# A change to a kernel

A Trainium2 kernel in raw Bass. Each change is traced through the code before it is run; then its result is given, and at the end why.

## The inputs

From the reference program:

~~~python
D_MODEL = 1024
BATCH = 1
SEQ = 128
DEPTH = 2
DEC_BATCH = 1
DEC_SEQ = 256
PAST_LEN = 128
GRID_W = 64
N_HEADS_A = 8
N_KV_A = 2
HD_A = 64
Q_BLOCK = 128
ROPE_THETA = 10000.0
N_HEADS_B = 4
DK_B = 64
DV_B = 128
GK_RANK = 16
GK_NORMALIZER = 16.0
GLA_CHUNK = 64
N_HEADS_C = 8
HD_C = 64
W_LORA = 64
A_LORA = 64
G_LORA = 128
GN_EPS = 64e-5
NORM_EPS = 1e-6
WIDTH_A = N_HEADS_A * HD_A
KV_A = N_KV_A * HD_A
WIDTH_BK = N_HEADS_B * DK_B
WIDTH_BV = N_HEADS_B * DV_B
WIDTH_C = N_HEADS_C * HD_C
N_BRANCH = 3
D_FF = ((8 * D_MODEL + 3 * 256 - 1) // (3 * 256)) * 256
OFF_QA = 0
OFF_KA = OFF_QA + WIDTH_A
OFF_VA = OFF_KA + KV_A
OFF_QB = OFF_VA + KV_A
OFF_KB = OFF_QB + WIDTH_BK
OFF_VB = OFF_KB + WIDTH_BK
OFF_GB = OFF_VB + WIDTH_BV
OFF_GKF = OFF_GB + WIDTH_BV
OFF_GKB = OFF_GKF + GK_RANK
OFF_C = OFF_GKB + GK_RANK
C_COLS = 3 * WIDTH_C + 2 * W_LORA + 2 * A_LORA + G_LORA
OFF_GATE = OFF_C + C_COLS
N_IN = OFF_GATE + N_BRANCH * D_MODEL
C_R = 0
C_K = C_R + WIDTH_C
~~~

The reference program's inputs, by name, type and shape:

~~~text
x_prompt: float32 [1, 128, 1024]
x_sample: float32 [1, 256, 1024]
cache_k: float32 [1, 2, 128, 2, 64]
cache_v: float32 [1, 2, 128, 2, 64]
state_gla: float32 [1, 2, 2, 4, 64, 128]
state_rwkv: float32 [1, 2, 2, 8, 64, 64]
c: float32 [1, 1024]
c_ctx: float32 [1024]
w_ada: float32 [2, 1024, 6144]
b_ada: float32 [2, 6144]
g_mix: float32 [2, 1024]
g_ffn: float32 [2, 1024]
w_in: float32 [2, 1024, 7328]
q_gain: float32 [2, 64]
k_gain: float32 [2, 64]
gk_w2: float32 [2, 2, 16, 256]
gk_b: float32 [2, 2, 256]
gla_gain: float32 [2, 128]
mu_c: float32 [2, 1920]
w0: float32 [2, 2, 512]
w2: float32 [2, 2, 64, 512]
a0: float32 [2, 2, 512]
a2: float32 [2, 2, 64, 512]
g2: float32 [2, 128, 512]
k_k: float32 [2, 512]
k_a: float32 [2, 512]
r_k: float32 [2, 8, 64]
lnx_w: float32 [2, 512]
lnx_b: float32 [2, 512]
w_po_a: float32 [2, 512, 1024]
w_po_b: float32 [2, 512, 1024]
w_po_c: float32 [2, 512, 1024]
w_out: float32 [2, 1024, 1024]
w_ffn_in: float32 [2, 1024, 5632]
w_ffn_out: float32 [2, 2816, 1024]
~~~

## The kernel

This version passes the check below. Parts that the changes do not touch are left out, as marked.

~~~python
import concourse.bass as bass
from concourse import mybir
from contextlib import ExitStack
import numpy as np
D = 1024
KD = D // 128
C = 3
CH = 128
T = C * CH
L = 2
NH_A, HD = 8, 64
DFF = 2816
# ... lines 13 to 26 left out
NCONST = _at
# ... lines 28 to 82 left out
def step_kernel(nc, x_prompt, x_sample, cache_k, cache_v, state_gla, state_rwkv, c, c_ctx,
# ... lines 84 to 90 left out
    with ExitStack() as ctx:
# ... lines 92 to 208 left out
        h0 = take(512, 8, 64)
# ... lines 210 to 234 left out
        psum_ready = sem("psum_ready")
# ... lines 236 to 254 left out
        PER = {}
        items, fills, place, finished = [], [], {}, []
        def filled(*tag):
            return place[tag][1] + 1
        def bank(*tag):
            side, n = place[tag]
            return banks[6 + n % 2] if side else banks[n % 6]
        def emptied(*tag):
            side, n = place[tag]
            row = fills if side else items
            key = row[n][0]
            return (fill_freed if side else freed)[key], sum(1 for k, _ in row[:n + 1] if k == key)
        def told(name, l, k=1):
            return l * PER.get(name, 0) + k
        def counting(key):
            counts, last, at = {}, [], [0]
            def tick(sm, name):
                counts[name] = counts.get(name, 0) + 1
                last[:] = [sm, counts[name]]
                return sm, 1
            def step():
                return tick(steps[key], "step")
            def tells(name):
                return tick(S[name], name)
            def empties(*tag):
                side = place[tag][0]
                sm, name = (fill_freed[key], "fills") if side else (freed[key], "empties")
                got = tick(sm, name)
                assert emptied(*tag)[1] == counts[name], (key, tag)
                return got
            def before(*tag):
                upto = finished.index(tag)
                while at[0] < upto:
                    at[0] += 1
                    t = finished[at[0] - 1]
                    if place.get(t, (0,))[0] and fills[place[t][1]][0] == key:
                        yield t
            return step, tells, empties, lambda: last, before
        PER.update(zeroed=0, strips_clear=0, squares=8, rstd=2, padded=2, ffo_half=8, normed=16, h_hi=24, h_lo=24, src_hi=1, src_lo=1, mg_hi=8, mg_lo=8, ff_hi=NF, ff_lo=NF,
                   att_squares=1, att_rstd=5, att_normed=5, att_keys=1, att_queries=1, att_max=24, att_probs=24,
                   gla_abs=1, gla_log=1, gla_beta=1, gla_exps=1, gla_scaled=1, gla_x=14, gla_xe=14,
                   gla_z=14, gla_far=FAR - 1, gla_near_v=1, gla_near_a=1, gla_osq=4, gla_rstd=4, rw_lora=1, rw_kksq=4, rw_kkr=4,
                   rw_logs=8, rw_exps=8, rw_terms=8, rw_empty=1, rw_cc=4, rw_off=4, rw_w=4, rw_inv=4, rw_zt=4, rw_zc=4, rw_zn=4, rw_h=8, rw_q=8, rw_keys=8, rw_kd=8, rw_factors=8, rw_bonus=4,
                   rw_ysq=4, rw_yr=4, shifted=15, branch_merged=16)
        NROWS = 17
        NPHASE = 5
        def barrier(eng, who, l, k):
            eng.drain().then_inc(phase[who], 1)
# ... lines 303 to 309 stand in the diff
            ada = [("ada", l, 8 + j) for j in range(16)]
            if k == 1:
                return [ada[0]] + [w for c in range(4) for w in (gate_of(0, 2 * c), gate_of(0, 2 * c + 1), ada[1 + c])]
            if k == 2:
# ... lines 314 to 327 stand in the diff
        def chunk(work):
            if work[0] == "ada":
                return work[1], "ada", work[2]
            kind, l, br, j = work
            return (l, "gate", 4 * br + j // 2) if kind == "gate" else (l, "po", 2 * br + j // 4)
        order = [(0, "ada", j) for j in range(8)]
        for l in range(layers):
            order += [(l, "in", j) for j in range(9)] + [(l, "gk", 0)] + [(l, "inc", j) for j in range(8)]
            for k in (1, 2, 3, 4):
                for work in side_plan(l, k):
                    if chunk(work) not in order:
                        order.append(chunk(work))
            order += [(l, "gate", 9 + j) for j in range(3)] + [(l, "po", 4), (l, "po", 5)]
            order += [(l, "out", j) for j in range(4)]
            later = [chunk(work) for work in next_ada(l)]
            order += later[0:1]
            for j in range(NF):
                order += [(l, "ffi", j)]
                if j % 2 and later and j // 2 < 7:
                    order += [later[j // 2 + 1]]
            order += [(l, "ffo", j) for j in range(16)]
        splits = [(l, name, j) for l, name, j in order
                  if name in ("in", "gk", "inc", "out", "ffi", "ffo") or name == "gate" and j >= 9 or name == "po" and j >= 4]
        def shaped(s, name, j):
            if name in ("ada", "in", "gate", "out"):
                return s.rearrange("p (k n) -> p k n", k=8)
            if name == "inc":
                return s[:, 0:1024 if j == 7 else 2048].rearrange("p (k n) -> p k n", k=8)
            if name == "gk":
                return s[:, 0:256].rearrange("p (k n) -> p k n", k=8)
            if name == "po":
                return s.rearrange("p (k n) -> p k n", k=4)
            if name == "ffi":
                return s.rearrange("p (k n) -> p k n", k=8)
            return s[:, 0:11 * 128].rearrange("p (k n) -> p k n", k=11)
        def weights(l, name, j):
            return shaped(ring[:, order.index((l, name, j)) % NSLOT, :], name, j)
        def source(l, name, j):
            win = w_in[l].rearrange("(k p) n -> p k n", p=128)
            if name == "ada":
                return w_ada[l].rearrange("(k p) n -> p k n", p=128)[:, :, 256 * j:256 * j + 256]
            if name in ("in", "inc", "gate"):
                at = {"in": 0, "inc": OFF_C, "gate": OFF_GATE}[name] + 256 * j
                return win[:, :, at:at + (128 if (name, j) == ("inc", 7) else 256)]
            if name == "gk":
                return win[:, :, OFF_GK:OFF_C]
            if name == "po":
                w = (w_po_a, w_po_b, w_po_c)[j // 2][l].rearrange("(k p) n -> p k n", p=128)
# ... lines 376 to 417 left out
        def _(pe):
# ... lines 419 to 421 left out
            def item(key, *tag):
                items.append((key, tag))
                place[tag] = 0, len(items) - 1
                finished.append(tag)
# ... lines 426 to 429 left out
            def fill_item(key, *tag):
                fills.append((key, tag))
# ... lines 432 to 480 left out
            def proj(l, chunk, tags, right, ready=None, width=128):
# ... lines 482 to 484 left out
                for i, (key, tag) in enumerate(tags):
# ... lines 486 to 488 left out
                    outs.append((b[0:width, 0:T], w_hi[:, :, cols], w_lo[:, :, cols]))
# ... lines 490 to 498 left out
            def turn_mod(l, j):
                pe.wait_ge(*emptied("ada", l, j))
# ... lines 501 to 505 left out
                finished.append(("modT", l, j))
            def side_steps(plan):
                rows = []
                for n, work in enumerate(plan):
                    kind, l, j = work[0], work[1], work[-1]
                    last_of_chunk = all(chunk(later) != chunk(work) for later in plan[n + 1:])
# ... lines 512 to 515 left out
                    if kind == "ada":
# ... lines 517 to 531 left out
                    finished.append(work)
                    if last_of_chunk:
                        fill_used(*chunk(work))
                    if kind == "ada":
                        rows.append(work[1:])
# ... lines 537 to 542 left out
            def fill(n):
                for _ in range(n):
                    next(side[0], None)
            def finish(l, k):
                for _ in side[0]:
                    pass
                finished.append(("phase", l, k))
            pe.wait_ge(*emptied("cond"))
            pe.wait_ge(S["strips_clear"], 1)
            side[0] = side_steps([("ada", 0, j) for j in range(8)])
            fill(2)
# ... lines 554 to 561 left out
            fill(2)
            for l in range(layers):
# ... lines 564 to 577 left out
                fill(3)
# ... lines 579 to 610 left out
                fill(3)
# ... lines 612 to 627 left out
                for pair in range(NPAIR + 3):
# ... lines 629 to 637 left out
                    fill(3 if pair % 3 == 0 else 2)
# ... lines 639 to 659 left out
                def near_blocks(kind, l, n, keys, queries):
                    pair = []
                    for f in range(2):
                        pe.wait_ge(*room())
                        pair.append(item("V", kind, l, n, f))
# ... lines 665 to 673 left out
                fill(4)
# ... lines 675 to 685 left out
                fill(6)
# ... lines 687 to 706 left out
                for n in range(2 * LEVELS):
                    fill(1)
# ... lines 709 to 713 left out
                    while len(far) < 4:
                        pe.wait_ge(*room())
                        far.append(item("A", "far", l, len(far)))
                    finished.append(("level", l, n))
# ... lines 718 to 734 left out
                for hh in range(4):
                    pe.wait_ge(*room())
                    outs_b.append(item("V", "ob", l, hh))
# ... lines 738 to 755 left out
                def loras(g):
                    hp, d = groups[g]
                    for name, w, src in (("wl", 1, 12), ("al", 2, 13)):
# ... lines 759 to 766 left out
                def grams(n):
# ... lines 768 to 770 left out
                    for d in range(2):
                        pe.wait_ge(*room())
                        pair.append(item("V", "NG", l, n, d))
# ... lines 774 to 799 left out
                def factor(n, d):
                    i = n % 2
                    pe.wait_ge(S["rw_factors"], told("rw_factors", l, 2 * n + 2))
                    for j in range(2):
                        pair = []
                        for h in range(2):
                            pe.wait_ge(*room())
                            pair.append(item("V", "MT", l, n, d, j, h))
# ... lines 808 to 814 left out
                def turned_factor(n, d):
# ... lines 816 to 818 left out
                    for h in range(2):
                        pe.wait_ge(*room())
                        pair.append(item("A", "BK", l, n, d, h))
# ... lines 822 to 855 left out
                def crossed(kind, key, n, rows, cols, left, right):
                    pair = []
                    for d in range(2):
                        pe.wait_ge(*room())
                        pair.append(item(key, kind, l, n, d))
# ... lines 861 to 947 left out
                steps = iter(FILLS)
                loras(1)
                fill(next(steps))
                loras(2)
                fill(next(steps))
                grams(0)
                fill(next(steps))
                pe.wait_ge(rwkv_in, 16 * (l + 1))
                pe.wait_ge(*room())
                b = item("V", "s0T", l)
# ... lines 958 to 961 left out
                fill(next(steps))
                grams(1)
                loras(4)
                fill(next(steps))
# ... lines 966 to 977 left out
                for n in range(4):
                    if n:
                        for d in range(2):
                            factor(n, d)
                            turned_factor(n, d)
                            fill(next(steps))
                        read(n)
                    fill(next(steps))
                    turned_values(n)
                    transitions(n)
                    fill(next(steps))
                    sources(n)
                    if n == 3:
                        for hp in range(4):
                            gated(hp)
                    fill(next(steps))
                    scan_step(n, 0)
                    if n < 3:
                        squares_of_blocks(n + 1)
                    if n == 3:
                        for hp in range(4):
                            bonus(hp)
                    fill(next(steps))
                    scan_step(n, 1)
                    if n < 3:
                        cubes_of_blocks(n + 1)
                    if n == 3:
                        for hp in range(3):
                            head_mean(hp)
                    if n < 2:
                        loras(2 * n + 5)
                    fill(next(steps))
                    scan_step(n, 2)
                    if n < 3:
                        sums_of_blocks(n + 1)
                    if n == 3:
                        for hp in range(3):
                            head_var(hp)
                    fill(next(steps))
                    outputs(n)
                    if n < 3:
                        whole_blocks(n + 1)
                    fill(next(steps))
                    if n < 3:
                        turned(n + 1)
                        values(n + 1)
                        turned_keys(n + 1)
                    if n == 0:
                        loras(6)
                    fill(next(steps))
                    if n < 2:
                        grams(n + 2)
                for d in range(2):
                    pe.wait_ge(*emptied("H", l, 3, 0, d))
                    pe.wait_ge(*room())
                    b = item("A", "sout", l, d)
                    for hp in range(4):
# ... lines 1035 to 1040 stand in the diff
                side[0] = side_steps(side_plan(l, 4))
                finish(l, 4)
                for j in range(1, 4):
                    proj(l, ("gate", 8 + j), [("A", ("gate2", l, 2 * j + i)) for i in range(2)], h_parts, ("h", l, 8) if j == 1 else None)
                pe.wait_ge(S["src_lo"], told("src_lo", l, 1))
                for j in range(2):
                    proj(l, ("po", 4 + j), [("V", ("po2", l, 4 * j + i)) for i in range(4)], (tiles(src_hi, 4), tiles(src_lo, 4)))
                for j in range(4):
                    proj(l, ("out", j), [("V", ("out", l, 2 * j + i)) for i in range(2)], (tiles(mg_hi, KD), tiles(mg_lo, KD)),
                         ("mg", l, 0) if j == 0 else None)
                norm_sum(l, 1)
                side[0] = side_steps(next_ada(l)) if next_ada(l) else iter(())
                fill(1)
                for j in range(NF):
                    proj(l, ("ffi", j), [("AV"[i], ("ffi", l, j, i)) for i in range(2)], h_parts, ("h", l, 16) if j == 0 else None)
                    if j % 2:
                        fill(1)
                for j in range(8):
                    pe.wait_ge(*room())
                    b = item("V", "ffo", l, j)
                    for half in range(2):
                        w_hi, w_lo, count = split(l, "ffo", 2 * j + half)
                        pe.wait_ge(S["w_lo"], count)
                        for k in range(11):
                            n = 11 * half + k
                            if j == 0:
                                pe.wait_ge(S["ff_lo"], told("ff_lo", l, n + 1))
                            pe.matmul(b[:, 0:T], w_hi[:, k, :], ff_hi[n], start=n == 0, stop=False)
                            pe.matmul(b[:, 0:T], w_hi[:, k, :], ff_lo[n], start=False, stop=False)
                            ins = pe.matmul(b[:, 0:T], w_lo[:, k, :], ff_hi[n], start=False, stop=n == NF - 1)
                        if half == 0:
                            ins.then_inc(S["ffo_half"], 1)
                    ins.then_inc(psum_ready, 1)
                    used(l, "ffo", 2 * j)
                    place_free[splits.index((l, "ffo", 2 * j))] = S["ffo_half"], told("ffo_half", l, j + 1)
                    used(l, "ffo", 2 * j + 1)
                if l + 1 < layers:
                    norm_sum(l + 1, 0)
                barrier(pe, "pe", l, 4)
            for cc in range(C):
                for q in range(2):
                    pe.wait_ge(*room())
                    b = item("AV"[q], "yT", cc, q)
                    for i in range(4):
                        ins = turn(b[:, 128 * i:128 * i + 128], x[:, 4 * q + i, CH * cc:CH * cc + CH])
                    ins.then_inc(psum_ready, 1)
        @block.sync
        def _(sp):
# ... lines 1089 to 1108 left out
        def _(gp):
# ... lines 1110 to 1117 left out
            for l in range(layers):
# ... lines 1119 to 1161 left out
                def off_blocks(n):
                    gp.wait_ge(S["rw_cc"], told("rw_cc", l, n + 1))
                    blocks12 = Nt[n % 2].rearrange("p d c (b q) -> p (d c) b q", b=4)
                    later = K("later").unsqueeze(1).unsqueeze(3).to_broadcast([128, 12, 4, 16])
                    gp.tensor_tensor(blocks12, blocks12, later, mult).then_inc(*tells("rw_off"))
                def substitution(n):
                    gp.wait_ge(S["rw_w"], told("rw_w", l, n + 1))
                    flat = W.rearrange("p j a i -> p (j a i)")
                    for a in range(2):
                        gp.memset(flat[:, 16 * a:512:33], 1.0).then_inc(*step())
                    for i in range(1, 15):
                        more = 15 - i
                        t = term[:, 0:2 * more * i].rearrange("p (j a k) -> p j a k", j=more, a=2)
                        gp.tensor_tensor(t, W[:, i + 1:16, :, i:i + 1].to_broadcast([128, more, 2, i]),
                                         W[:, i, :, 0:i].unsqueeze(1).to_broadcast([128, more, 2, i]), mult).then_inc(*step())
                        gp.wait_ge(*last())
                        gp.tensor_tensor(W[:, i + 1:16, :, 0:i], W[:, i + 1:16, :, 0:i], t, add).then_inc(*(step() if i < 14 else tells("rw_inv")))
                        if i < 14:
                            gp.wait_ge(*last())
                def own_blocks(n):
                    gp.wait_ge(S["rw_zc"], told("rw_zc", l, n + 1))
                    if n % 2:
                        gp.wait_ge(S["rw_bonus"], told("rw_bonus", l, n + 1))
                    for d in range(2):
                        if d:
                            gp.wait_ge(*emptied("QQ", l, n, 0))
                        z = Zc[:, 6 * d:6 * d + 6, :].unsqueeze(2).to_broadcast([128, 6, 4, 16])
                        own16 = K("own16").unsqueeze(1).unsqueeze(3).to_broadcast([128, 6, 4, 16])
                        ins = gp.tensor_tensor(Zn[n % 2][d].rearrange("p c (b q) -> p c b q", b=4), z, own16, mult)
                        if d == 0:
                            ins.then_inc(*step())
                    ins.then_inc(*tells("rw_zn"))
                def factors(g):
                    hp, d = groups[g]
                    i = hp % 2
                    c6 = lambda ap: ap.rearrange("p (c q) -> p c q", c=6)
                    at, bt = ar[i][d], BT[i][d]
                    gp.wait_ge(S["rw_kd"], told("rw_kd", l, g + 1))
                    gp.tensor_tensor(kdp[i][d], kdp[i][d], pc[:, 4 + hp, :], mult).then_inc(*step())
                    gp.wait_ge(*last())
                    gp.wait_ge(S["rw_terms"], told("rw_terms", l, g + 1))
                    gp.tensor_tensor(bt[:, :, 1, :], bt[:, :, 1, :], c6(kdp[i][d]), mult).then_inc(*step())
                    if d == 1:
                        gp.tensor_tensor(kdp[i][0], kdp[i][0], kdp[i][1], add).then_inc(*step())
                    gp.tensor_tensor(at[:, :, 1, :], at[:, :, 1, :], c6(pc[:, hp, :]), mult).then_inc(*tells("rw_factors"))
                def bonus_rows(hp):
                    both = kdp[hp % 2][0]
                    gp.wait_ge(S["rw_factors"], told("rw_factors", l, 2 * hp + 2))
# ... lines 1210 to 1222 stand in the diff
                bonus_rows(1)
                own_blocks(1)
                factors(4)
                factors(5)
                off_blocks(2)
                substitution(2)
                own_blocks(2)
                factors(6)
                factors(7)
                off_blocks(3)
                substitution(3)
                bonus_rows(2)
                bonus_rows(3)
                own_blocks(3)
                gp.wait_ge(*emptied("sout", l, 1))
                gp.dma_start(new_rwkv[0, l].rearrange("d n i j -> i (d n) j"),
                             gate[0:64, 4:7, :].rearrange("p a b -> p (a b)")[:, 0:1024].rearrange("p (n j) -> p n j", n=16)).then_inc(outs, 16)
                gp.wait_ge(outs, 64 * l + 64)
                barrier(gp, "pool", l, 3)
                gp.dma_start(x[:, :, :], x_kept).then_inc(x_back, 16)
                if l < layers - 1:
                    gp.dma_start(cst[:, RELOAD], const[:, RELOAD]).then_inc(consts_back, 16)
                    gp.wait_ge(consts_back, 16 * (l + 1))
                barrier(gp, "pool", l, 4)
            for cc, dst in enumerate((y_prompt[0], y_sample[0, 0:CH], y_sample[0, CH:2 * CH])):
                for q in range(2):
                    gp.wait_ge(*emptied("yT", cc, q))
                    gp.dma_start(dst[:, 512 * q:512 * q + 512], h[:, :, :].rearrange("p a b -> p (a b)")[:, D * cc + 512 * q:D * cc + 512 * q + 512]).then_inc(outs, 16)
            gp.wait_ge(outs, 64 * layers + 96)
        @block.scalar
        def _(act):
            step, tells, empties, last, before = counting("A")
            A = act.activation
            told_ada = []
            def side_work(*tag):
                for t in before(*tag):
                    if t[0] == "ada":
                        l, j = t[1:]
                        if len(told_ada) >= 2:
                            act.wait_ge(fill_ready, filled("modT", *told_ada[-2]))
                        told_ada.append((l, j))
                        act.wait_ge(fill_ready, filled(*t))
                        A(modrow[:, j % 2, :], bank(*t)[:, 0:256], ACT.Copy).then_inc(*empties(*t))
                        continue
                    kind, l, br, j = t
                    if br == 0:
                        place = mg[:, j, :]
                    elif br == 1:
                        place = gtmp[:, j % 2, :]
                        if j >= 2:
                            act.wait_ge(S["branch_merged"], told("branch_merged", l, j - 1))
                    else:
                        place = last_gates[j]
                        act.wait_ge(fill_ready, filled("po", l, 1, 7))
                    act.wait_ge(fill_ready, filled(*t))
                    A(place, bank(*t)[:, 0:T], ACT.Tanh, scale=0.5).then_inc(*empties(*t))
# ... lines 1279 to 1324 left out
            for l in range(layers):
# ... lines 1326 to 1438 left out
                A(pc[:, 14, :], pc[:, 14, :], ACT.Tanh, scale=0.5).then_inc(*step())
                A(pc[:, 12, :], pc[:, 12, :], ACT.Tanh).then_inc(*step())
                act.wait_ge(*last())
                A(pc[:, 14, :], pc[:, 14, :], ACT.Copy, bias=0.5, scale=0.5).then_inc(*tells("rw_lora"))
                act.wait_ge(S["gla_beta"], told("gla_beta", l, 1))
                A(edT, tot, ACT.Exp, scale=1.0 / 16).then_inc(*step())
                A(qe[:, 0:2, :], be[:, 0:2, :], ACT.Exp, scale=1.0 / 16).then_inc(*step())
                A(qe[:, 2:4, :], qe[:, 2:4, :], ACT.Exp, scale=1.0 / 16).then_inc(*step())
                A(ke[:, 0:2, :], ke[:, 0:2, :], ACT.Exp, scale=1.0 / 16).then_inc(*step())
                A(ke[:, 2:4, :], be[:, 2:4, :], ACT.Exp, scale=-1.0 / 16).then_inc(*tells("gla_exps"))
                act.wait_ge(*last())
                for hp in range(4):
                    A(kkn[hp], kkn[hp], ACT.Exp, scale=-0.5).then_inc(*tells("rw_kkr"))
                for m in range(4):
                    side_work("khT", l, m)
                    act.wait_ge(psum_ready, filled("khT", l, m))
                    b = bank("khT", l, m)
                    A(kht[:, m, :], b[:, 0:256], ACT.Copy).then_inc(*empties("khT", l, m))
                for n in range(2 * LEVELS):
                    act.wait_ge(S["gla_x"], told("gla_x", l, n + 1))
                    A(xl[n % 2], xl[n % 2], ACT.Exp, scale=1.0 / 16).then_inc(*tells("gla_xe"))
                    if n < FAR:
                        side_work("level", l, n)
                        continue
                    if n < FAR + 2:
                        for a in (2 * (n - FAR), 2 * (n - FAR) + 1):
                            act.wait_ge(psum_ready, filled("far", l, a))
                            A(att[:, a, :], bank("far", l, a)[:, 0:T], ACT.Copy).then_inc(*empties("far", l, a))
                    side_work("att", l, n, 0)
                act.wait_ge(*last())
                for f in range(2):
                    act.wait_ge(*emptied("att", l, 2 * LEVELS - 1, f))
                for q in (2, 3):
                    ins = A(near_part(q), diag[32 * q:32 * q + 32, :, :, :].rearrange("p f b q -> p (f b) q"), ACT.Copy)
                    ins.then_inc(*(step() if q == 2 else tells("gla_near_a")))
                for hh in range(4):
                    act.wait_ge(*emptied("ob", l, hh))
                    A(lg[:, hh, :], pb[:, 4 + hh, :], ACT.Square).then_inc(*tells("gla_osq"))
                for hh in range(4):
                    side_work("obms", l, hh)
                    act.wait_ge(psum_ready, filled("obms", l, hh))
                    b = bank("obms", l, hh)
                    A(zz[:, hh, :], b[:, 0:T], ACT.Ln, bias=eps[:, 0:1], scale=1.0 / 128).then_inc(*empties("obms", l, hh))
                act.wait_ge(*last())
                for hh in range(4):
                    A(zz[:, hh, :], zz[:, hh, :], ACT.Exp, scale=-0.5).then_inc(*tells("gla_rstd"))
                side_work("phase", l, 2)
# ... lines 1486 to 1494 stand in the diff
                    act.wait_ge(*last())
                    A(sg, sg, ACT.Copy, bias=0.5, scale=0.5).then_inc(*empties("wl", l, g))
                    side_work("al", l, g)
                    act.wait_ge(psum_ready, filled("al", l, g))
                    b = bank("al", l, g)
                    A(aa, b[:, 0:T], ACT.Tanh, bias=P(l, "a0", 4 * d + hp), scale=0.5).then_inc(*empties("al", l, g))
                def rates(g):
                    hp, d = groups[g]
                    act.wait_ge(*emptied("al", l, g))
                    if hp > 1:
                        act.wait_ge(S["rw_bonus"], told("rw_bonus", l, hp - 1))
                    A(kdp[hp % 2][d], aa, ACT.Identity, bias=oka[:, hp:hp + 1], scale=P(l, "k_a", hp)).then_inc(*tells("rw_kd"))
                def exps(g):
                    hp, d = groups[g]
                    i = hp % 2
                    act.wait_ge(S["rw_logs"], told("rw_logs", l, g + 1))
                    sums, dist, dist_own = marks if g in (1, 3) else (Gs, Ds, Dx)
                    G6, D6, Dx6 = (t.rearrange("p (c q) -> p c q", c=6) for t in (sums, dist, dist_own))
                    if g >= 4:
                        act.wait_ge(*emptied("RT", l, hp - 2, 1))
                    A(es[i][d][:, d, :], G6[:, :, 31], ACT.Exp, scale=-C0).then_inc(*step())
                    A(es[i][d][:, 1 - d, :], D6[:, :, 63], ACT.Exp, scale=-C0).then_inc(*step())
                    A(ar[i][d][:, :, 0, :], (Dx6, D6)[d], ACT.Exp, scale=(-C0, C0)[d]).then_inc(*step())
                    A(ar[i][d][:, :, 1, :], (D6, Dx6)[d], ACT.Exp, scale=(-C0, C0)[d]).then_inc(*step())
                    A(BT[i][d][:, :, 1, :], (D6, Dx6)[d], ACT.Exp, scale=(C0, -C0)[d]).then_inc(*tells("rw_exps"))
                def factor(n, d):
                    for h in range(2):
                        side_work("BK", l, n, d, h)
                        act.wait_ge(psum_ready, filled("BK", l, n, d, h))
                        b = bank("BK", l, n, d, h)
                        A(BK[:, d, h, :, :].rearrange("p c q -> p (c q)"), b[:, 0:T], ACT.Copy).then_inc(*empties("BK", l, n, d, h))
                def values(n):
                    for swap in range(2):
                        side_work("VT", l, n, swap)
                        act.wait_ge(psum_ready, filled("VT", l, n, swap))
                        b = bank("VT", l, n, swap)
                        v = b[:, 0:T].rearrange("p (m q) -> p m q", m=3)
                        for d in range(2):
                            for h in range(2):
                                half = 1 - h ^ d
                                ins = A(Q[hr[half], d, h, half ^ swap:6:2, :], v[hr[half], :, 64 * h:64 * h + 64], ACT.Copy)
                                if d + h < 2:
                                    ins.then_inc(*step())
                        ins.then_inc(*empties("VT", l, n, swap))
                def copied(kind, out, n, d):
                    side_work(kind, l, n, d)
                    act.wait_ge(psum_ready, filled(kind, l, n, d))
# ... lines 1542 to 1696 left out
        def _(dve):
            step, tells, empties, last, before = counting("V")
            tt, ts, stt, cp = dve.tensor_tensor, dve.tensor_scalar, dve.scalar_tensor_tensor, dve.tensor_copy
            def side_work(*tag):
                for t in before(*tag):
                    l, j = t[1], t[-1]
                    dve.wait_ge(fill_ready, filled(*t))
                    b = bank(*t)
                    if t[0] == "modT":
                        bias = par[:, l, ROW["b_ada"] + 2 * j:ROW["b_ada"] + 2 * j + 2].unsqueeze(2).to_broadcast([128, 2, 2])
                        strips = b[:, 0:256].rearrange("p (a s c) -> p a c s", a=2, s=4)[:, :, 0:2, :]
                        dve.tensor_reduce(modsum[:, j % 2, :, :], strips, AX.X, add).then_inc(*empties(*t))
                        dve.wait_ge(*last())
                        tt(mod[:, l, 2 * j:2 * j + 2, :], modsum[:, j % 2, :, :], bias, add).then_inc(*step())
                        continue
                    dve.wait_ge(*emptied("gate", *t[1:]))
                    if t[2] == 0:
                        stt(out=mg[:, j, :], in0=mg[:, j, :], scalar=1.0, in1=b[:, 0:T], op0=add, op1=mult).then_inc(*empties(*t))
                    else:
                        stt(out=gtmp[:, j % 2, :], in0=gtmp[:, j % 2, :], scalar=1.0, in1=b[:, 0:T], op0=add, op1=mult).then_inc(*empties(*t))
                        dve.wait_ge(*last())
                        tt(mg[:, j, :], mg[:, j, :], gtmp[:, j % 2, :], add).then_inc(*tells("branch_merged"))
# ... lines 1719 to 1765 left out
            def parameters(l):
# ... lines 1767 to 1769 left out
                cp(par[:, l, :], b[:, 0:128]).then_inc(*empties("par", l))
            parameters(0)
            dve.wait_ge(*last())
            for k in range(1, KD, 2):
# ... lines 1774 to 1776 left out
                cp(x[:, k, :], b[:, 0:T]).then_inc(*empties("xT", k))
            parameters(1)
            dve.wait_ge(*last())
            for l in range(layers):
# ... lines 1781 to 1837 left out
                for g in range(2):
# ... lines 1839 to 1841 left out
                    cp(kd[:, g, 0:128], b[:, 0:128]).then_inc(*step())
# ... lines 1843 to 1854 left out
                for pair in range(NPAIR + 3):
# ... lines 1856 to 1865 left out
                    if pair >= 5 and (pair - 5) % 3 == 0:
# ... lines 1867 to 1870 left out
                        cp(pa[:, p, :], b[:, 0:T]).then_inc(*empties("oa", l, p))
# ... lines 1872 to 1899 left out
                cp(tot, be.rearrange("p a (c q) -> p a c q", c=C)[:, :, :, CH - 1]).then_inc(*step())
# ... lines 1901 to 1917 left out
                for m, (cc, d) in enumerate(combos):
# ... lines 1919 to 1921 left out
                    if m < 2:
                        cp(sfin[:, d, :, :].rearrange("p a b -> p (a b)"), b[:, 0:256]).then_inc(*empties("kv", l, m))
# ... lines 1924 to 1960 left out
                for q in (0, 1):
                    ins = cp(near_part(q), diag[32 * q:32 * q + 32, :, :, :].rearrange("p f b q -> p (f b) q"))
                    ins.then_inc(*(step() if q == 0 else tells("gla_near_v")))
                for hh in range(4):
# ... lines 1965 to 1967 left out
                    cp(pb[:, 4 + hh, :], b[:, 0:T]).then_inc(*empties("ob", l, hh))
# ... lines 1969 to 1980 left out
                def logs(g):
                    sums, dist, dist_own = marks if g in (1, 3) else (Gs, Ds, Dx)
                    side_work("wl", l, g)
                    dve.wait_ge(*emptied("wl", l, g))
# ... lines 1985 to 1994 left out
                def terms(g):
# ... lines 1996 to 2006 left out
                    cp(ee[hp % 3][d][:, ends], es1[:, ends]).then_inc(*tells("rw_terms"))
# ... lines 2008 to 2072 left out
                def whole_blocks(n):
                    for d in range(2):
                        cp(ZZs[n % 2][:, d, :, :], taken("FF", n, d)).then_inc(*empties("FF", l, n, d))
                def factor(n, d):
                    i, hp = n % 2, n
                    for j in range(2):
                        for h in range(2):
                            side_work("MT", l, n, d, j, h)
                            dve.wait_ge(psum_ready, filled("MT", l, n, d, j, h))
                            b = bank("MT", l, n, d, j, h)
                            tt(MMt[:, d, h, 3 * j:3 * j + 3, :], c3(b[:, 0:T]), over(seen[:, d, :], 3), mult).then_inc(*empties("MT", l, n, d, j, h))
                    if d:
                        for e in range(2):
                            c = scanned(e, 0)[1]
                            ts(HS[:, e, c, :], h0[:, 4 * e + hp, :], es[i][e][:, 0, c:c + 1], None, mult).then_inc(*tells("rw_h"))
                def bonus(hp):
                    side_work("bonus", l, hp)
                    dve.wait_ge(psum_ready, filled("bonus", l, hp))
                    b = bank("bonus", l, hp)
                    tt(pc[:, k_ + hp, :], b[:, 0:T], pc[:, v_ + hp, :], mult).then_inc(*empties("bonus", l, hp))
                def centered(hp):
                    side_work("gnm", l, hp)
                    dve.wait_ge(psum_ready, filled("gnm", l, hp))
                    b = bank("gnm", l, hp)
                    stt(out=pc[:, hp, :], in0=b[:, 0:T], scalar=-1.0 / HD, in1=pc[:, hp, :], op0=mult, op1=add).then_inc(*empties("gnm", l, hp))
                def normed_heads(hp):
                    o = pc[:, hp, :]
                    dve.wait_ge(S["rw_yr"], told("rw_yr", l, hp + 1))
                    stt(out=o, in0=o, scalar=P(l, "lnx_w", hp), in1=sq[hp], op0=mult, op1=mult).then_inc(*step())
                    dve.wait_ge(*last())
                    stt(out=o, in0=o, scalar=P(l, "lnx_b", hp), in1=pc[:, k_ + hp, :], op0=add, op1=add).then_inc(*step())
                    dve.wait_ge(*last())
                    dve.wait_ge(*emptied("gc", l, hp))
                    tt(o, o, kkb[hp], mult).then_inc(*step())
                def unit_keys(hp):
                    dve.wait_ge(S["rw_kkr"], told("rw_kkr", l, hp + 1))
                    stt(out=kkb[hp], in0=pc[:, k_ + hp, :], scalar=P(l, "k_k", hp), in1=kkn[hp], op0=mult, op1=mult).then_inc(*step())
                unit_keys(0)
                logs(0)
                dve.wait_ge(*last())
                keys(0)
                logs(1)
                terms(0)
                keys(1)
                unit_keys(1)
                terms(1)
                grams(0)
                begin(0)
# ... lines 2121 to 2135 stand in the diff
                logs(4)
                squared_blocks(0)
                factor(0, 0)
                summed_blocks("SS", 0)
                factor(0, 1)
                summed_blocks("EE", 0)
                whole_blocks(0)
                for n in range(4):
                    if n:
                        factor(n, 0)
                        factor(n, 1)
                    if n == 1:
                        logs(6)
                    reads(n)
                    if n < 2:
                        keys(2 * n + 4)
                    transitions(n)
                    if n < 3:
                        inverses(n + 1)
                    scan_step(n, 0)
                    if n < 3:
                        squared_blocks(n + 1)
                    if n < 2:
                        terms(2 * n + 4)
                    if n == 3:
                        for hp in range(4):
                            bonus(hp)
                    scan_step(n, 1)
                    if n < 3:
                        summed_blocks("SS", n + 1)
                    if n < 2:
                        logs(2 * n + 5)
                    if n == 3:
                        for hp in range(3):
                            centered(hp)
                    scan_step(n, 2)
                    if n < 3:
                        summed_blocks("EE", n + 1)
                    if n < 2:
                        keys(2 * n + 5)
                    if n < 3:
                        whole_blocks(n + 1)
                    if n < 2:
                        terms(2 * n + 5)
                        grams(n + 2)
                        begin(n + 2)
                for hp in range(2):
                    normed_heads(hp)
# ... lines 2184 to 2247 left out
            for cc in range(C):
# ... lines 2249 to 2251 left out
                cp(h[:, :, :].rearrange("p a b -> p (a b)")[:, D * cc + 512:D * cc + 1024], b[:, 0:512]).then_inc(*empties("yT", cc, 1))
# ... lines 2253 to 2257 left out
def kernel(**inputs):
# ... lines 2259 to 2264 left out
    for name in _INS:
        a = _np.ascontiguousarray(inputs[name])
        arrays[f"in_{name}_dram"] = a
        args.append(nc.dram_tensor(f"in_{name}_dram", a.shape, _mybir.dt.from_np(a.dtype), kind="ExternalInput").ap())
    arrays["in_const_dram"] = constants()
    args.append(nc.dram_tensor("in_const_dram", (128, NCONST), _mybir.dt.float32, kind="ExternalInput").ap())
    for i, shape in enumerate(_OUTS):
        args.append(nc.dram_tensor(f"out_{i}_dram", shape, _mybir.dt.float32, kind="ExternalOutput").ap())
# ... lines 2273 to 2275 left out
~~~

## The check

Each version is built for the chip and then run in the instruction-level simulator with its race detector on. The run must end, and the outputs must be finite and agree with the reference within bounds. A version can fail by a data race, a semaphore race, a deadlock, NaN or inf, wrong values, a read of memory that it has not written, or a refusal by the build. The simulator fills memory that was never written with NaN and refuses most reads of bytes that still belong to an earlier tile. The race detector takes semaphore waits and drains, with what follows from them, as order. Queue order serves between TensorE's matmuls and transposes, except in the row-tile case below; on another engine it does not order a compute instruction's write after an earlier compute instruction's read, whatever the distance. It also counts as data races, when nothing orders them, two engines on one PSUM bank and 32-partition quadrant, reads included; two matmuls from different row tiles of one tiling mode into one bank and quadrant; and two Pool instructions in which different Q7 cores both read or both write the same 16 partitions, the cores being counted from each operand's start partition. A wait on an engine's compute instruction covers its earlier compute instructions. Most reads of SBUF or PSUM bytes last written under another tensor's name are refused, padding included.

## Change 1, to the kernel above

~~~diff
--- before.py
+++ after.py
@@ -303,7 +303,7 @@
             for other in phase:
                 if other != who:
                     eng.wait_ge(phase[other], l * NPHASE + k + 1)
-        FILLS = (4, 4, 4, 4, 0, 0, 1, 1, 1, 1, 1, 1, 2, 1, 1, 0, 1, 1, 1, 1, 1, 1, 2, 1, 1, 0, 1, 1, 1, 1, 1, 1, 0, 1, 1, 0, 1, 1, 1, 1, 0, 0, 0)
+        FILLS = (4, 2, 6, 4, 0, 0, 1, 1, 1, 1, 1, 1, 2, 1, 1, 0, 1, 1, 1, 1, 1, 1, 2, 1, 1, 0, 1, 1, 1, 1, 1, 1, 0, 0, 0, 0, 0, 0, 0, 0, 0, 0, 0)
         def side_plan(l, k):
             gate_of = lambda br, j: ("gate", l, br, j)
             po_of = lambda br, j: ("po", l, br, j)
@@ -314,14 +314,15 @@
                 po = [po_of(0, j) for j in range(8)]
                 return po[0:4] + [ada[5]] + po[4:8] + [ada[6], gate_of(1, 0), gate_of(1, 1), ada[7]]
             if k == 4:
-                return [gate_of(2, j) for j in range(2)]
+                return [gate_of(2, j) for j in range(2)] + [ada[15]]
             plan = []
             for j in range(8):
                 plan.append(po_of(1, j))
                 if j < 6:
                     plan.append(gate_of(1, j + 2))
-                if j % 4 == 3:
-                    plan += ada[8 + j - 3:8 + j + 1]
+                if j == 3:
+                    plan += ada[8:14]
+            plan.append(ada[14])
             return plan
         def next_ada(l):
             return [("ada", l + 1, j) for j in range(8)] if l + 1 < layers else []
@@ -1035,6 +1036,7 @@
                         ins = turn(b[0:64, 128 * hp:128 * hp + 128], hfin[:, 4 * d + hp, :])
                     ins.then_inc(psum_ready, 1)
                 head_mean(3)
+                fill(2)
                 head_var(3)
                 finish(l, 3)
                 barrier(pe, "pe", l, 3)
@@ -1210,13 +1212,13 @@
                     gp.tensor_tensor(both, both, P(l, "r_k", hp).to_broadcast([128, T]), mult).then_inc(*step())
                     gp.wait_ge(*last())
                     gp.tensor_tensor(pc[:, 4 + hp, :], both, pc[:, hp, :], mult).then_inc(*tells("rw_bonus"))
+                off_blocks(0)
+                substitution(0)
                 factors(0)
                 factors(1)
-                off_blocks(0)
-                substitution(0)
+                own_blocks(0)
                 factors(2)
                 factors(3)
-                own_blocks(0)
                 off_blocks(1)
                 substitution(1)
                 bonus_rows(0)
@@ -1486,9 +1488,9 @@
                 barrier(act, "act", l, 2)
                 def decays(g):
                     hp, d = groups[g]
+                    side_work("wl", l, g)
                     if g:
                         act.wait_ge(S["rw_keys"], told("rw_keys", l, g))
-                    side_work("wl", l, g)
                     act.wait_ge(psum_ready, filled("wl", l, g))
                     b = bank("wl", l, g)
                     A(sg, b[:, 0:T], ACT.Tanh, bias=P(l, "w0", 4 * d + hp), scale=0.5).then_inc(*step())
@@ -2121,15 +2123,15 @@
                 logs(2)
                 keys(2)
                 unit_keys(2)
-                side_work("s0T", l)
-                dve.wait_ge(psum_ready, filled("s0T", l))
-                b = bank("s0T", l)
-                cp(h0.rearrange("p a b -> p (a b)"), b[:, 0:512]).then_inc(*empties("s0T", l))
                 logs(3)
                 terms(2)
                 keys(3)
                 unit_keys(3)
                 terms(3)
+                side_work("s0T", l)
+                dve.wait_ge(psum_ready, filled("s0T", l))
+                b = bank("s0T", l)
+                cp(h0.rearrange("p a b -> p (a b)"), b[:, 0:512]).then_inc(*empties("s0T", l))
                 grams(1)
                 inverses(0)
                 begin(1)
~~~

### Trace

1. Hunks in order.
 - `FILLS`: second and third entries become 2 and 6, and the tail becomes zeros.
 - `side_plan`: `ada[15]` moves to k=4, `ada[8:14]` follows j=3, `ada[14]` ends phase 3.
 - PE: `fill(2)` between `head_mean(3)` and `head_var(3)`; touches banks 6 and 7.
 - Pool: `off_blocks(0)`, `substitution(0)` go before `factors(0)`; `own_blocks(0)` before `factors(2)`.
 - ACT: `side_work("wl", l, g)` goes before the `rw_keys` wait.
 - DVE: the s0T copy into `h0` goes after `terms(3)`.

2. `FILLS` length. Old: 6+6+4+6+4+6+4+7 = 43. New: 6+6+4+6+4+6+11 = 43. `next(steps)` cannot run dry. Sums: old 48; new 16+6+4+6+4+6 = 42, then the 2 from `fill(2)`.

3. Plan contents. Old phase 3: 8 po, 6 gate, 8 ada = 22. New: 8+6+6+1 = 21, and phase 4 gets one. All of `ada[8]` to `ada[15]` appear once. `order` is built from `side_plan` through `chunk`, so the ring, `source` and `weights` follow the new order. `gate(1,2)` and `gate(1,3)` share chunk gate 5, and `last_of_chunk` is computed from the plan. Nothing is lost.

4. Does `ada[15]` (chunk 23) arrive in time? It covers `mod` rows 46 and 47, the last of 48. `finish(l, 4)` drains it before any `gate2`, `out` or `ffo` item. PE `turn_mod` waits `emptied("ada", l, j)`, met by ACT side work, which already has to handle the two phase-4 gates. ACT's wait is on `told_ada[-2]`, chunk 21, whose turn lies in phase 3. DVE must process modT 23 before the last residual. Its phase-4 side-work calls are left out; for l=0 `next_ada` puts modT fills into the same stretch, so DVE code there handles modT. The exact call stays unseen.

5. `fill(2)`: can PE stall on a bank whose consumer needs `head_var(3)`? A modT or po issued in these two steps is emptied by DVE's next side work, perhaps only after `normed_heads(3)`, which waits `rw_yr`. PE is stuck only if a fill two places later needs it within the same two steps. `FILLS` gives 42 steps for 21 works before that. The yields inside `side_steps` are left out, but 42 is twice 21: if each work took two steps, only a tail such as the turn of `ada[14]` would be left. That turn needs the ada bank emptied by ACT. ACT can do so at sout or before the last variance item, since the gnm item it depends on was issued before the fill. No cycle shows.

6. Pool, n=0. `off_blocks(0)` waits `rw_cc` 1 and `substitution(0)` waits `rw_w` 1, from the `begin(0)` stage. Could those need `rw_factors`? PE `factor` waits `told("rw_factors", l, 2 * n + 2)` itself, after `grams(0)`, so that wait would be redundant if grams had it. The lines of grams are partly left out; the printed ones show no dependence. `factors(0)` and `factors(1)` then follow without needing PE.

7. `own_blocks(0)` before `factors(2)`: it waits `rw_zc` 1 and `emptied("QQ", l, 0, 0)`. `factors(3)` is printed as needed by PE `factor(1, d)`, after all of n=0, and by `bonus_rows(1)`, which in both orders follows `substitution(1)`. No printed cycle.

8. Lost coverage: `rw_inv` 1 no longer covers `factors(0)` and `(1)`, and `rw_zn` 1 no longer covers `(2)` and `(3)`. Factors touch `kdp`, `BT`, `ar` and `pc`. PE takes them after `rw_factors`; ACT overwrites `kdp` after `rw_bonus` and `ar`/`BT` for g>=4 after `emptied("RT", ...)`, which follows PE's factor-gated use. Closed by those waits.

9. ACT side work earlier. It writes `modrow`, guarded by the modT wait, and `gtmp`, guarded by `branch_merged`. The `rw_keys` wait still precedes the Tanh into `sg`. Here the `rw_keys` wait moves behind the bank-emptying, so that emptying waits for less than before and the swap adds no deadlock; DVE passes `keys(g-1)` without ACT's `decays(g)`.

10. s0T. `logs(3)` opens with `side_work("wl", l, 3)`, so fills before s0T are served at the same point; the later `side_work("s0T")` finds `at[0]` past it and yields nothing. V items order: logs, terms and keys show no V item emptied, so s0T still follows NG 0 and precedes NG 1, and the assert holds. Bank reuse: PE needs s0T's bank six items later; wl3, al3, NG1 twice, wl4 fit between, so `logs(3)` gets its item. `h0` is first read in `factor(0, 1)`, after `grams(1)` and further waits on PE.

11. Forecast: no fault follows. The riskiest access is the modT bank in `fill(2)` and in phase 4. A deadlock is the residual risk.

Verdict before the run: it passes the check (chance of passing: 77 in 100).

### Result

The version passed the check. It also gave the right result on a Trainium2 chip.

## Why change 1 passed

A near version deadlocked:

~~~text
DeadlockException: Deadlock detected!
simulate(): machine quiescent with 9 timeline(s) still parked — deadlock:
  Core 0: PE waits for SP, SP waits for PE.
  Core 0: PE is stuck at I-2509 (EventSemaphore, just before kernel.py:518): w_arrived2 (Sem115) is 224 and must be >= 240. SP I-14573 (DMACopy, kernel.py:1103) would add 16, but SP is stuck at it; 70 more instructions would add to it.
  Core 0: SP is stuck at I-14573 (DMACopy, kernel.py:1103): fill_ready (Sem101) is 55 and must be >= 61. PE I-2517 (Matmult, kernel.py:518) would add 1, but comes 8 instructions after I-2509, where PE is stuck; 108 more instructions would add to it.
[cut]
~~~

From that version to this one:

~~~diff
--- before.py
+++ after.py
@@ -304,5 +304,5 @@
                 if other != who:
                     eng.wait_ge(phase[other], l * NPHASE + k + 1)
-        FILLS = (4, 2, 6, 4, 0, 0, 1, 1, 1, 1, 1, 1, 2, 1, 1, 0, 1, 1, 1, 1, 1, 1, 2, 1, 1, 0, 1, 1, 1, 1, 1, 0, 0, 1, 0, 0, 0, 0, 0, 0, 0, 0, 0)
+        FILLS = (4, 2, 6, 4, 0, 0, 1, 1, 1, 1, 1, 1, 2, 1, 1, 0, 1, 1, 1, 1, 1, 1, 2, 1, 1, 0, 1, 1, 1, 1, 1, 1, 0, 0, 0, 0, 0, 0, 0, 0, 0, 0, 0)
         def side_plan(l, k):
             gate_of = lambda br, j: ("gate", l, br, j)
@@ -315,5 +315,5 @@
                 return po[0:4] + [ada[5]] + po[4:8] + [ada[6], gate_of(1, 0), gate_of(1, 1), ada[7]]
             if k == 4:
-                return [gate_of(2, j) for j in range(2)]
+                return [gate_of(2, j) for j in range(2)] + [ada[15]]
             plan = []
             for j in range(8):
@@ -321,5 +321,7 @@
                 if j < 6:
                     plan.append(gate_of(1, j + 2))
-                plan.append(ada[8 + j])
+                if j == 3:
+                    plan += ada[8:14]
+            plan.append(ada[14])
             return plan
         def next_ada(l):
~~~

The riskiest edit is the new `side_plan` for phase 3, because `order`, and so the ring slot of every chunk, follows it. `weights` takes `order.index(...) % NSLOT`, and in `side_steps` a chunk's slot is given back only at `if last_of_chunk:`. `NSLOT` is not printed, but the near run fixes it.

Counting `order` there for layer 0 gives `po` 2 index 41, `gate` 5 index 42, `ada` 16 index 43 and `ada` 17 index 44. PE waits for `w_arrived2` 240, the 15th load of slot 2. Index 44 is 2 + 14·3, so three slots fit. That slot still holds `po` 2, needed until `po_of(1, 3)`. PE reaches `ada` 17 after `po_of(1, 1)` and `gate_of(1, 3)`. SP waits for `fill_ready` 61, likely the count of `po_of(1, 3)`, while it stands at 55. Each waits for the other.

`if j == 3:` with `plan += ada[8:14]` prevents this: `po` 2, `gate` 5 and `gate` 6 take 41 to 43, and `ada` 16 at 44 is wanted only after `po_of(1, 3)`. `plan.append(ada[14])` does the same for `po` 3: 50, `gate` 7 at 51, `ada` 22 at 52, and index 53 comes after `po_of(1, 7)`. The rule comes from the code and the message.

The trace in hindsight. The forecast was right, but no step decided the real risk. Step 3 saw that `order` follows the plan and ended "Nothing is lost" without asking how many new chunks open while `po` 2 is still in use. Recounted: two (`gate` 5 and 6) here, as in the kernel before; in the near version `gate` 5 and `ada` 16 open first, and `ada` 17 is the third, whose load needs the held slot. Step 11 named "the modT bank in `fill(2)`" as riskiest; the near run shows the weight ring as a real one. Its counts, 43 entries, sums 48 and 42, 21 works, hold. Step 5 guessed two steps per work, since the yields are left out; steps 4, 6 and 10 also lean on unseen lines. The pass settles their deadlock doubts for this version in the simulator.

To carry over. When a change reorders works that share a streamed chunk, number the chunks by first use and check that, between a chunk's first and last use, PE needs no chunk NSLOT or more places later, since that load needs the held slot.
